# A change to a kernel

A Trainium2 kernel in raw Bass. Each change is traced through the code before it is run; then its result is given, and at the end why.

## The inputs

From the reference program:

~~~python
D_MODEL = 1024
BATCH = 1
SEQ = 128
DEPTH = 1
DEC_BATCH = 1
DEC_SEQ = 1024
PAST_LEN = 128
GRID_W = 64
N_DIR = 2
N_DN_HEADS = 8
DN_HEAD_DIM = 128
D_DN = N_DN_HEADS * DN_HEAD_DIM
D_RG = 1024
N_RG_BLOCKS = 8
RG_BLOCK = D_RG // N_RG_BLOCKS
D_MIX = D_DN + D_RG
CONV_W = 4
CONV_PAD_L = 2
CONV_PAD_R = CONV_W - 1 - CONV_PAD_L
CHUNK = 64
RG_C = 8.0
EPS = 1e-6
OFF_Z = 3 * D_DN
OFF_B = 4 * D_DN
OFF_A = OFF_B + N_DIR * N_DN_HEADS
OFF_RX = OFF_A + N_DIR * N_DN_HEADS
OFF_RG = OFF_RX + D_RG
D_IN = OFF_RG + D_RG
kernel_name = 'hybrid_deltanet_rglru_diffusion_step'
_drawn_inputs = setup_inputs
def setup_inputs(seed: int = 0) -> dict:
    key = jax.random.key(seed)
    ks = jax.random.split(key, 23)
    f32 = jnp.float32
    nrm = lambda k, shape, s: s * jax.random.normal(k, shape, f32)
    L = DEPTH
    dt = jnp.exp(jax.random.uniform(ks[14], (L, N_DIR, N_DN_HEADS), f32, math.log(1e-3), math.log(1e-1)))
    u = jax.random.uniform(ks[22], (L, N_DIR, D_RG), f32, 0.9, 0.999)
    log_sig = jnp.log(u) / RG_C
    return {
        'x_prompt': nrm(ks[0], (BATCH, SEQ, D_MODEL), 1.0),
        'x_sample': nrm(ks[1], (DEC_BATCH, DEC_SEQ, D_MODEL), 1.0),
        'state_delta': nrm(ks[2], (DEC_BATCH, L, N_DIR, N_DN_HEADS, DN_HEAD_DIM, DN_HEAD_DIM), 0.3),
        'state_rglru': nrm(ks[3], (DEC_BATCH, L, N_DIR, D_RG), 0.5),
        'c': nrm(ks[4], (DEC_BATCH, D_MODEL), 1.0),
        'c_ctx': nrm(ks[5], (D_MODEL,), 1.0),
        'ada_w': nrm(ks[6], (L, D_MODEL, 3 * D_MODEL), D_MODEL ** -0.5),
        'ada_b': nrm(ks[7], (L, 3 * D_MODEL), 0.02),
        'pre_norm_w': 1.0 + nrm(ks[8], (L, D_MODEL), 0.02),
        'post_norm_w': 1.0 + nrm(ks[9], (L, D_MODEL), 0.02),
        'w_in': nrm(ks[10], (L, D_MODEL, D_IN), D_MODEL ** -0.5),
        'w_out': nrm(ks[11], (L, D_MIX, D_MODEL), D_MIX ** -0.5),
        'dn_conv_w': nrm(ks[12], (L, CONV_W, 3 * D_DN), CONV_W ** -0.5),
        'dn_a_log': jnp.log(jax.random.uniform(ks[13], (L, N_DIR, N_DN_HEADS), f32, 1.0, 16.0)),
        'dn_dt_bias': dt + jnp.log(-jnp.expm1(-dt)),
        'dn_norm_w': 1.0 + nrm(ks[15], (L, DN_HEAD_DIM), 0.02),
        'rg_conv_w': nrm(ks[16], (L, CONV_W, D_RG), CONV_W ** -0.5),
        'rg_conv_b': nrm(ks[17], (L, D_RG), 0.01),
        'rg_w_r': nrm(ks[18], (L, N_DIR, N_RG_BLOCKS, RG_BLOCK, RG_BLOCK), RG_BLOCK ** -0.5),
        'rg_b_r': nrm(ks[19], (L, N_DIR, D_RG), 0.01),
        'rg_w_i': nrm(ks[20], (L, N_DIR, N_RG_BLOCKS, RG_BLOCK, RG_BLOCK), RG_BLOCK ** -0.5),
        'rg_b_i': nrm(ks[21], (L, N_DIR, D_RG), 0.01),
        'rg_lam': log_sig - jnp.log(-jnp.expm1(log_sig)),
    }
def setup_inputs(seed=0):
    import zlib
    import numpy as np
    out = dict(_drawn_inputs(seed))
    spreads = {}
    factors = {'state_delta': 4.599,
     'state_rglru': 5.957,
     'post_norm_w': 15.892,
     'dn_norm_w': 27.297,
     'rg_conv_b': 3.656,
     'rg_b_r': 44.057,
     'rg_b_i': 8.0}
    for name, (base, spread) in spreads.items():
        noise = np.random.default_rng([zlib.crc32(name.encode()), seed]).standard_normal(out[name].shape)
        drawn = base * np.exp(spread * noise) if base else spread * noise
        out[name] = __import__('jax').numpy.asarray(drawn.astype(out[name].dtype))
    for name, factor in factors.items():
        out[name] = (out[name] * factor).astype(out[name].dtype)
    return out
~~~

## The kernel

This version passes the check below. Parts that the changes do not touch are left out, as marked.

~~~python
import math
from contextlib import ExitStack
import numpy as np
import concourse.bass as bass
from concourse import mybir
ALU = mybir.AluOpType
ACT = mybir.ActivationFunctionType
AX = mybir.AxisListType
F32 = mybir.dt.float32
F32R = mybir.dt.float32r
P = 128
D = 1024
KT = D // P
HEADS = 8
NCH = 9
TOK = NCH * P
GAP = 2
TW = TOK + GAP
RAW = 2 + TW + 1
GROUPS = [(0, 386), (386, 384), (770, 384)]
DIRS = 2
INST = DIRS * NCH
# ... lines 23 to 27 left out
BLK = 32
SQ = BLK * BLK
# ... lines 30 to 33 left out
def col(c):
    return 0 if c == 0 else GAP + P * c
class Count:
    def __init__(self, sem, before, per_head):
        self.sem, self.before, self.per_head = sem, before, per_head
    def at(self, head, n):
        return head * self.per_head + (self.before + n)
    def prev(self, head, n):
        return self.at(head, n - self.per_head)
    def next(self, head, n):
        return self.at(head, n + self.per_head)
class Chain:
    def __init__(self, engine, sem):
        self.engine, self.sem, self.n = engine, sem, 0
# ... lines 48 to 59 left out
def hybrid_layer(nc, x_prompt, x_sample, state_delta, state_rglru, c, c_ctx, ada_w, ada_b, pre_norm_w,
# ... lines 61 to 64 left out
    with ctx:
        def sem(name):
            return ctx.enter_context(nc.semaphore(name))
        sizes = {
            "hT": KT * TW, "w": 2 * KT * P, "w_hi": 2 * KT * P, "hT_hi": KT * TW,
            "raw": 2 * RAW, "kq": 2 * TW, "vT": TW, "xf": TW, "decay": 2 * TOK,
            "nmat": 2 * TOK, "ktok": TOK, "vtok": TOK, "sub": 3 * SQ, "sub_tmp": 256, "Z": INST * P,
# ... lines 72 to 78 stand in the diff
        FIRST = sizes["hT"] + sizes["w"] + sizes["w_hi"]
        with ExitStack() as plain:
            hT, w_raw, w_hi = (plain.enter_context(nc.sbuf_tensor(n, [P, sizes[of]], kind))
                               for n, of, kind in (("hT", "hT", F32), ("w_raw", "w", F32), ("w_hi", "w_hi", F32R)))
# ... lines 83 to 92 left out
        at, off = {}, 0
# ... lines 94 to 96 left out
        def view(name, start=0, n=None):
            n = sizes[name] - start if n is None else n
            return arena[:, at[name] - FIRST + start:at[name] - FIRST + start + n]
# ... lines 100 to 103 left out
        raw = view("raw").rearrange("p (j t) -> p j t", j=2)
        kq = view("kq").rearrange("p (j t) -> p j t", j=2)
        kT, qT = kq[:, 0], kq[:, 1]
        vT = view("vT")
        xf = view("xf")
        decay = view("decay").rearrange("p (m i) -> p m i", i=P)
        nmat = view("nmat").rearrange("p (m i) -> p m i", i=P)
        ktok = view("ktok").rearrange("p (c d) -> p c d", d=P)
        vtok = view("vtok").rearrange("p (c d) -> p c d", d=P)
        sub = [view("sub", i * SQ, SQ) for i in range(3)]
        block_in, block_T = (s.rearrange("p (m c) -> p m c", c=BLK) for s in (sub[0], sub[2]))
        Z = view("Z").rearrange("p (m i) -> p m i", i=P)
        Zt = view("Zt").rearrange("p (m i) -> p m i", i=P)
        Qb = view("sub", SQ, 2 * 3 * 64).rearrange("p (b m i) -> p b m i", b=2, i=64)
        def pair_cols(t, m, odd):
            return t[:, m].rearrange("p (b t c) -> p b t c", t=2, c=BLK)[:, :, odd]
        sz, sg = view("sz"), view("sg")
        RA, RB, RC, RH = (view("rg", i * TW, TW) for i in range(4))
        rhs_v, vt, vd, S_new = (view("sub", 2 * SQ + 2 * P * i, 2 * P).rearrange("p (d v) -> p d v", d=2) for i in range(4))
# ... lines 123 to 128 stand in the diff
            spare += n
            return arena[:, spare - FIRST - n:spare - FIRST]
        tri = before_heads(2 * P).rearrange("p (d i) -> p d i", d=2)
        mask32 = view("mask32", 0, 4).rearrange("p (d b) -> p d b", d=2)
        mask64 = view("mask32", 4, 2)
        colsA, colsB = view("colsA"), view("colsB")
        ones = before_heads(P)
        ba = before_heads(NCH * 32).rearrange("p (c n) -> p c n", n=32)
        cols = {n: view(n).rearrange("p (c n) -> p c n", n=16) for n in ("cum", "beta", "eG", "edec", "gl")}
        cols["tot"] = before_heads(NCH * 16).rearrange("p (c n) -> p c n", n=16)
        o_tok = RA[:, 0:TOK].rearrange("p (c d) -> p c d", d=P)
        hc = view("head_cols")
        small = before_heads(88)
# ... lines 142 to 148 stand in the diff
        hcc = {n: hc[:, 100 + i * 10:100 + i * 10 + NCH]
               for i, n in enumerate(("ssk", "ssq", "rk2", "rkinv", "sso", "rstd", "epsq"))}
        st_rg = hc[:, 244:260].rearrange("p (d b) -> p d b", b=8)
# ... lines 152 to 169 left out
        square_out = view("rg", 3 * TW, D)
        base[0] = at["kq"]
        baT, G_rows = early(TW), early(2 * TOK).rearrange("p (d t) -> p d t", d=2)
# ... lines 173 to 178 left out
        banks = [ctx.enter_context(nc.psum_tensor(f"bank{i}", [P, 512], F32)) for i in range(8)]
        scr_G = nc.dram_tensor("scr_G", (DIRS, HEADS, TOK), F32, kind="Internal").ap()
        scr_o = nc.dram_tensor("scr_o", (2 * HEADS, P, TOK), F32, kind="Internal").ap()
# ... lines 182 to 200 left out
        w_hi_made = Count(sem("w_hi_made"), 9, 6)
        w_lo_made = Count(sem("w_lo_made"), 9, 6)
        projected = Count(sem("projected"), 24, 18)
# ... lines 204 to 211 stand in the diff
        S_in = Count(sem("S_in"), 0, 2)
        wg_in = Count(sem("wg_in"), 0, 4)
        head_cols_made = Count(sem("head_cols_made"), 0, 4)
        masked = Count(sem("masked"), 0, 2)
        decay_exped = Count(sem("decay_exped"), 0, INST)
# ... lines 217 to 288 left out
        def _(sp):
            sp.dma_start(rowsA[0:96, :], dn_conv_w[0].rearrange("j (t p) -> (j t) p", p=P)).then_inc(rows_in, 16)
            sp.dma_start(rowsA[96:128, :], rg_conv_w[0].rearrange("j (t p) -> (j t) p", p=P)).then_inc(rows_in, 16)
            for first, src in ((B_C, c_ctx.rearrange("(k p) -> k p", p=P)), (B_C + 8, c[0].rearrange("(k p) -> k p", p=P)),
# ... lines 293 to 299 left out
                sp.dma_start(rowsB[first:first + src.shape[0], :], src).then_inc(rows_in, 16)
# ... lines 301 to 323 left out
            def load_w(slot, src):
                sp.dma_start(w_raw[:, slot], src).then_inc(w_loaded[slot].sem, 16)
# ... lines 326 to 337 left out
            def load_rows(head):
                for d in range(DIRS):
                    sp.dma_start(g_rows[:, d], scr_G[d, bd(head, 1), :].to_broadcast([P, TOK])).then_inc(decay_in.sem, 16)
# ... lines 341 to 344 left out
            def load_gates(head):
                for n, src in enumerate((rg_w_r[0, 0], rg_w_r[0, 1], rg_w_i[0, 0], rg_w_i[0, 1])):
                    sp.dma_start(wg[:, n], src[bd(head, 1)].rearrange("a k j -> (a k) j")).then_inc(wg_in.sem, 16)
# ... lines 348 to 362 left out
            def loads_a(b):
                load_tile(4, b)
                load_tile(5, b)
                sp.wait_ge(unblocked.sem, unblocked.next(b, 2))
# ... lines 367 to 426 left out
        def _(gp):
            own = Chain(gp, g_own)
            own(gp.memset(ident, 0.0))
            own(gp.affine_select(out=ident, in_=ident, compare_op=ALU.not_equal, fill=1.0, base=0,
                                 pattern=[[-1, P]], channel_multiplier=1))
            own(gp.memset(tri, 1.0))
            own(gp.affine_select(out=tri[:, 0], in_=tri[:, 0], compare_op=ALU.is_ge, fill=0.0, base=0,
                                 pattern=[[1, P]], channel_multiplier=-1))
# ... lines 435 to 440 stand in the diff
                    r = 2 * b + 1 - d
                    own(gp.memset(mask32[BLK * r:BLK * r + BLK, d, b:b + 1], 1.0))
            own(gp.memset(mask64[64:P, 0:1], 1.0))
# ... lines 444 to 448 left out
            own(gp.memset(sub[0], 0.0))
# ... lines 450 to 456 left out
            runs = [(0, 0, P), (P, P + GAP, TOK - P)]
            def head_col(n, to, head):
                gp.tensor_copy(hcv[to], chv[n][:, bd(head, 1)].rearrange("p a d c -> p (a d) c")).then_inc(head_cols_made.sem, 1)
            def masks(b):
                gp.wait_ge(decay_in.sem, decay_in.next(b, 2) * 16)
# ... lines 462 to 466 left out
            def phase_a(b):
# ... lines 468 to 470 left out
                gp.wait_ge(decay_exped.sem, decay_exped.next(b, INST))
                own(gp.tensor_tensor(clear_mark, ident[:, 0:1], ident[:, 0:1], ALU.mult))
# ... lines 473 to 514 left out
        def _(pe):
            pe.wait_ge(consts_made, 1)
            pe.wait_ge(rows_in, 16 * 11)
            pe.transpose(banks[6][:, 0:P], rowsA, ident).then_inc(cols_turned, 1)
            pe.transpose(banks[7][:, 0:B_ROWS], rowsB[0:B_ROWS, :], ident[0:B_ROWS, 0:B_ROWS]).then_inc(cols_turned, 1)
            pe.wait_ge(silu_c_made, 1)
            for n in range(NCH):
                pe.wait_ge(x_normed, n + 1)
                for half in range(2):
                    if n:
                        pe.wait_ge((h_made_v, h_made_a)[half], 4 * n)
                    for k in range(4):
                        mm = pe.transpose(banks[6 + half][:, P * k:P * k + P],
                                          x_in[:, n % 2, P * (4 * half + k):P * (4 * half + k) + P], ident)
                    mm.then_inc(x_turned, 1)
                if n < KT:
                    pe.wait_ge(ada_in[n], 16)
                    for j in range(6):
                        mm = pe.matmul(banks[j][0:2, :], silu_c[:, :, n], adaw[:, n, 512 * j:512 * j + 512],
                                       start=(n == 0), stop=(n == KT - 1))
                        if n == KT - 1:
                            mm.then_inc(ada_done, 1)
            pe.wait_ge(h_made_v, 4 * NCH)
            for m in range(16):
                pe.wait_ge(mod_row_made, m // 4 + 1)
                mm = pe.transpose(banks[6][:, 2 * m:2 * m + 2], mod_row[0:2, P * m:P * m + P], ident[0:2, 0:2])
            mm.then_inc(mod_turned, 1)
# ... lines 542 to 547 left out
            for g, (o, n) in enumerate(GROUPS):
                pe.wait_ge(h_lo_made, KT * (2 + g) + 1)
                for k in range(KT):
                    mm = split_product(banks[5 + g][:, 0:n], k == 0, k == KT - 1, 1, k, slice(o, o + n))
                if g == 2:
                    mm.then_inc(ba_done, 1)
            def project_first(tile):
                pe.wait_ge(w_lo_made.sem, tile + 2)
                for g, (o, w) in enumerate(GROUPS):
# ... lines 557 to 559 left out
                    for k in range(KT):
                        mm = split_product(banks[n % 2][:, 0:w], k == 0, k == KT - 1, tile % 2, k, slice(o, o + w))
                    mm.then_inc(projected.sem, 1)
            def project(first, count, b):
                for u in range(first, first + count):
# ... lines 565 to 568 left out
                    if k == 0:
                        if n < 2:
                            pe.wait_ge(gate_tanh.sem, gate_tanh.at(b, 11 + n))
                        elif n >= 16:
                            pe.wait_ge(gate_tanh.sem, gate_tanh.next(b, n - 14))
# ... lines 574 to 576 left out
                    mm = split_product(proj_bank(n)[:, 0:w], k == 0, k == KT - 1, j % 2, k, slice(o, o + w))
                    if k == KT - 1:
                        mm.then_inc(projected.sem, 1)
            project_first(0)
            pe.wait_ge(baT_made, 3)
            for ch in range(NCH):
                mm = pe.transpose(banks[2][:, 32 * ch:32 * ch + 32], baT[0:32, col(ch):col(ch) + P], ident[0:32, 0:32])
            mm.then_inc(ba_turned, 1)
# ... lines 585 to 593 left out
            for d in range(DIRS):
                if d == 1:
                    pe.wait_ge(G_taken, 2)
                for ch in range(NCH):
                    mm = pe.matmul(banks[row_banks[d][ch // 4]][0:8, P * (ch % 4):P * (ch % 4) + P],
                                   g[:, ch, 8 * d:8 * d + 8], tri[:, d], start=True, stop=True)
                    if ch % 4 == 3 or ch == NCH - 1:
# ... lines 601 to 612 stand in the diff
                    for i in range(3):
                        mm = pe.transpose(banks[5 + n][:, P * i:P * i + P], o_tok[:, 3 * n + i], ident)
                    mm.then_inc(o_turned.sem, 1)
            def gate(i, b):
# ... lines 617 to 619 left out
                else:
                    pe.wait_ge(gate_tanh.sem, gate_tanh.next(b, i - 1))
                pe.matmul(banks[i % 2][:, 0:n], wg[:, 2 * of_input + d], xf[:, o:o + n], start=True, stop=True)\
                  .then_inc(gated.sem, 1)
            def phase_a(b, first=False):
                pe.wait_ge(silued.sem, silued.at(b, 3))
                if first:
                    pe.wait_ge(G_taken, 8)
# ... lines 628 to 641 stand in the diff
                                       kT[:, col(ch):col(ch) + P], kq[:, :, col(ch):col(ch) + P], start=True, stop=True)
                    mm.then_inc(scored.sem, 1)
                    if f == 2:
                        project(51, 5, b)
# ... lines 646 to 658 stand in the diff
                for i in range(3):
# ... lines 660 to 666 stand in the diff
                    if g >= 2:
                        pe.wait_ge(Q_taken.sem, Q_taken.at(b, 6 * level + g - 1))
                    elif level:
# ... lines 670 to 675 left out
                    for i in range(3):
                        m = 3 * g + i
                        cols_in = Zt[:, m, 64 * d:64 * d + 64] if level else pair_cols(Zt, m, d)
                        mm = pe.matmul(bank[:, 64 * i:64 * i + 64], nmat[:, m], cols_in, start=True, stop=True)
                    mm.then_inc(Q_done.sem, 1)
                def join32(g):
                    bank, d = 3 if g % 2 == 0 else 6, 0 if g < 3 else 1
# ... lines 683 to 687 left out
                    for i in range(3):
                        pe.matmul(banks[bank][:, 64 * i:64 * i + 64], Z[:, 3 * g + i], Qb[:, g % 2, i], start=True, stop=True)
                    for i in range(3):
                        mm = pe.matmul(banks[bank + 1][0:64, 64 * i:64 * i + 64], Qb[:, g % 2, i],
                                       pair_cols(Z, 3 * g + i, 1 - d), start=True, stop=True)
                    mm.then_inc(dZ_done.sem, 1)
                def join64(g):
                    bank = banks[3 if g % 2 == 0 else 6]
# ... lines 696 to 698 left out
                    r, to = (hi, lo) if g < 3 else (lo, hi)
                    for i in range(3):
                        mm = pe.matmul(bank[to, 64 * i:64 * i + 64], Qb[:, g % 2, i], Z[:, 3 * g + i, r], start=True, stop=True)
                    mm.then_inc(dZ_done.sem, 1)
# ... lines 703 to 772 left out
            pe.transpose(banks[7][0:16, 0:P], hc[:, 244:260], ident).then_inc(states_turned, 1)
            def out_tile(buf, n, first=False):
# ... lines 775 to 778 left out
                for half in range(2):
                    for k in range(16):
# ... lines 781 to 784 left out
                        for i, (a, b) in enumerate(((ot_hi, wo_hi), (ot_hi, wo_lo), (ot_lo, wo_hi))):
                            mm = pe.matmul(banks[2 * buf + half][:, :], a[:, buf, kk], b[:, k, cc],
                                           start=(k == 0 and i == 0), stop=(k == 15 and i == 2))
                mm.then_inc(y_done, 1)
# ... lines 789 to 795 left out
        def _(act):
# ... lines 797 to 799 left out
            def x_tile(buf, n):
# ... lines 801 to 805 left out
                act.activation(square_out, x_in[:, buf], ACT.Square, accum_out=x_ss[:, buf:buf + 1]).then_inc(x_squared, 1)
# ... lines 807 to 809 left out
                first = 0 if isinstance(n, int) and n == 0 else GAP + P * n
                for k in range(4):
                    act.activation(hT[:, 4 + k, bd(first, P)], banks[7][:, P * k:P * k + P], ACT.Copy).then_inc(h_made_a, 1)
# ... lines 813 to 821 left out
            def high_w(slot, loaded):
                act.wait_ge(w_loaded[slot].sem, loaded)
                act.activation(w_hi[:, slot], w_raw[:, slot], ACT.Copy).then_inc(w_hi_made.sem, 1)
            act.wait_ge(consts_made, 1)
            act.activation(hT_hi[:, :, P:P + GAP], hT[:, :, P:P + GAP], ACT.Copy).then_inc(h_hi_made, 1)
            for n, (s, o, w) in enumerate(SEGMENTS):
# ... lines 828 to 832 left out
                for k in range(KT):
# ... lines 834 to 837 left out
                    act.activation(hT_hi[:, k, o:o + w], hT[:, k, o:o + w], ACT.Copy).then_inc(h_hi_made, 1)
# ... lines 839 to 841 left out
            def take_first(n):
                o, w = GROUPS[n % 3]
                act.wait_ge(projected.sem, n + 1)
                act.activation(raw[:, n // 3 % 2, 2 + o:2 + o + w], banks[n % 2][:, 0:w], ACT.Copy).then_inc(proj_taken.sem, 1)
            def take_projection(n, b):
# ... lines 847 to 849 left out
                if j < 4:
                    if g == 0:
                        act.wait_ge(conv_done.sem, conv_done.at(b, j + 1))
                    act.activation(raw[:, j % 2, 2 + o:2 + o + w], proj_bank(n)[:, 0:w], ACT.Copy).then_inc(proj_taken.sem, 1)
                else:
# ... lines 855 to 858 left out
                    act.activation((sz, sg)[j - 4][:, o:o + w], proj_bank(n)[:, 0:w], ACT.Copy).then_inc(proj_taken.sem, 1)
# ... lines 860 to 881 left out
            for to, src in ((kT, RA), (qT, RB)):
                act.activation(to, src, ACT.Silu, scale=2.0).then_inc(silued.sem, 1)
            for n in range(9, 12):
# ... lines 885 to 890 stand in the diff
                                   accum_out=hcc["sso"][:, ch:ch + 1]).then_inc(o_squared.sem, 1)
            def take_gate(i, b):
                d, of_input, (o, n) = i // 6, i % 6 // 3, GROUPS[i % 3]
                to, bias = (RC, bi_h) if of_input else (RA, br_h)
                act.wait_ge(gated.sem, gated.at(b, i + 1))
                act.activation(to[:, o:o + n], banks[i % 2][:, 0:n], ACT.Tanh, scale=0.5, bias=bias[:, d:d + 1])\
# ... lines 897 to 902 left out
            def decay_squared(d, b):
                act.wait_ge(rg_t_made.sem, rg_t_made.at(b, 3 * d + 2))
                act.activation(RC, RA, ACT.Square).then_inc(rg_t_made.sem, 1)
# ... lines 906 to 908 left out
            def phase_a(b, first=False):
                for n in range(3):
                    act.wait_ge(turned.sem, turned.next(b, n + 1))
# ... lines 912 to 921 stand in the diff
                take_projection(6, b)
                act.wait_ge(head_cols_made.sem, head_cols_made.next(b, 1))
                if not first:
                    act.wait_ge(stepped.sem, stepped.at(b, 18))
                for d in range(DIRS):
                    act.wait_ge(masked.sem, masked.next(b, d + 1))
                    for ch in range(NCH):
                        m = NCH * d + ch
                        act.activation(decay[:, m], Zt[:, m], ACT.Exp, bias=hcv["ncum"][:, d, ch:ch + 1])\
# ... lines 931 to 933 left out
                act.wait_ge(ss_done.sem, ss_done.next(b, 1))
                act.activation(hcc["rkinv"], hcc["ssk"], ACT.Sqrt).then_inc(rk_root.sem, 1)
                if not first:
                    act.wait_ge(o_meaned.sem, o_meaned.at(b, 1))
                    act.activation(hcc["rstd"], hcc["rstd"], ACT.Sqrt).then_inc(o_rooted.sem, 1)
# ... lines 939 to 942 left out
                act.wait_ge(rk_root.sem, rk_root.next(b, 1))
                for n in range(3):
                    act.wait_ge(turned.sem, turned.next(b, 3 + n + 1))
                    for i in range(3):
                        c1 = 3 * n + i
                        act.activation(vtok[:, c1], banks[2 + n][:, P * i:P * i + P], ACT.Copy,
                                       scale=hcc["rkinv"][:, c1:c1 + 1]).then_inc(turn_taken.sem, 1)
                take_projection(11, b)
                high_w(1, w_loaded[1].at(b, 3) * 16)
                for n in (12, 13):
# ... lines 953 to 966 stand in the diff
                    act.wait_ge(oz_stored.sem, oz_stored.at(b, 1) * 16)
                for i in range(3):
                    first_gate(i, b)
                first_decay(b)
                take_projection(16, b)
                act.wait_ge(Zt_cleared.sem, Zt_cleared.next(b, 1))
                for d in range(DIRS):
                    src = block_T if d else block_in
                    act.wait_ge(unblocked.sem, unblocked.next(b, d + 1))
                    if d:
                        take_projection(17, b)
                    for q in range(4):
                        r = slice(BLK * q, BLK * q + BLK)
                        act.activation(Zt[r, NCH * d:NCH * d + NCH, r], src[r, NCH * d:NCH * d + NCH, :], ACT.Copy)\
                           .then_inc(Zt_placed.sem, 1)
            def joins(b, last=False):
                def take_joined(level, g):
                    act.wait_ge(dZ_done.sem, dZ_done.at(b, 6 * level + g + 1))
                    m = slice(3 * g, 3 * g + 3)
                    if level:
                        ps = banks[3 + 3 * (g % 2)][:, 0:3 * 64].rearrange("p (m i) -> p m i", i=64)
                        r, cc = (slice(0, 64), slice(64, P)) if g < 3 else (slice(64, P), slice(0, 64))
                        act.activation(Z[r, m, cc], ps[r], ACT.Copy).then_inc(dZ_taken.sem, 1)
                        return
                    for to, bank, below in ((Zt, 3, g < 3), (Z, 4, g >= 3)):
                        ps = banks[bank + 3 * (g % 2)][:, 0:3 * 64].rearrange("p (m i) -> p m i", i=64)
                        for n in (0, 1):
                            r, cc = (2 * n + 1, 2 * n) if below else (2 * n, 2 * n + 1)
                            r, cc, bc = (slice(BLK * i, BLK * i + BLK) for i in (r, cc, n))
                            act.activation(to[r, m, cc], ps[r if to is Zt else bc, :, bc], ACT.Copy).then_inc(dZ_taken.sem, 1)
# ... lines 997 to 1026 left out
            def scan(b, last=False):
                done = [0, 0]
                for step in range(NCH):
                    chunk = (step, step if step == 0 else NCH - step)
                    for to, scale in ((vd, "Pdec"), (vt, "Pk")):
                        if to is vd and step == NCH - 1:
                            continue
                        for d in range(DIRS):
                            act.wait_ge(solved.sem, solved.at(b, 2 * step + d + 1))
                            c1 = slice(chunk[d], chunk[d] + 1)
                            act.activation(to[:, d], banks[2 + d][:, P:2 * P], ACT.Copy, scale=hcv[scale][:, d, c1])\
# ... lines 1038 to 1045 left out
                    if step == 3:
                        for x in (sz, sg):
                            act.activation(x, x, ACT.Silu).then_inc(silued.sem, 1)
# ... lines 1049 to 1054 left out
                if not last:
                    act.wait_ge(conv_done.sem, conv_done.at(b, 1))
                    act.wait_ge(KS_done.sem, KS_done.at(b, 16))
                    act.activation(kT, k_conv, ACT.Silu, scale=2.0).then_inc(silued.sem, 1)
                    take_projection(5, b)
# ... lines 1060 to 1065 stand in the diff
                o, n = GROUPS[i]
                act.wait_ge(gated.sem, gated.next(b, i + 1))
                act.activation(RA[:, o:o + n], banks[i % 2][:, 0:n], ACT.Tanh, scale=0.5, bias=br_h[:, 0:1])\
                   .then_inc(gate_tanh.sem, 1)
            def first_decay(b):
                act.wait_ge(gate_tanh.sem, gate_tanh.next(b, 3))
                act.activation(RB, RA, ACT.Tanh, scale=nc8_h[:, 0:1], bias=nc8_h[:, 0:1]).then_inc(rg_t_made.sem, 1)
                act.wait_ge(rg_t_made.sem, rg_t_made.next(b, 1))
                act.activation(RA, RA, ACT.Exp, scale=c8_h[:, 0:1], bias=c8_h[:, 0:1]).then_inc(rg_t_made.sem, 1)
                act.wait_ge(rg_t_made.sem, rg_t_made.next(b, 2))
                act.activation(RC, RA, ACT.Square).then_inc(rg_t_made.sem, 1)
            phase_a(-1, first=True)
# ... lines 1078 to 1084 left out
            act.activation(hcc["rstd"], hcc["rstd"], ACT.Sqrt).then_inc(o_rooted.sem, 1)
            def high_part(buf, n, loaded):
# ... lines 1087 to 1089 left out
                act.activation(ot_hi[:, buf], ot[:, buf], ACT.Copy).then_inc(ot_hi_made, 1)
            def y_tile(buf, n):
                act.wait_ge(y_done, n + 1)
                for half in range(2):
                    if not (isinstance(n, int) and n == 0 and half == 0):
                        act.wait_ge(y_squared, 2 * n + half)
                    act.activation(y_junk[:, 512 * half:512 * half + 512], banks[2 * buf + half][:, :], ACT.Square,
                                   accum_out=y_ss[:, 4 * buf + half:4 * buf + half + 1]).then_inc(y_squared, 1)
# ... lines 1098 to 1101 left out
            for k in range(16):
# ... lines 1103 to 1105 left out
                act.activation(wo_hi[:, k], wo[:, k], ACT.Copy).then_inc(wo_hi_made, 1)
# ... lines 1107 to 1118 left out
        def _(dve):
# ... lines 1120 to 1134 left out
            def x_tile(buf, n, loaded):
# ... lines 1136 to 1146 left out
                first = 0 if prompt else GAP + P * n
                for k in range(4):
                    dve.tensor_copy(hT[:, k, bd(first, P)], banks[6][:, P * k:P * k + P]).then_inc(h_made_v, 1)
# ... lines 1150 to 1270 left out
            def rg_piece(what, d, b):
                if what == "u":
                    dve.wait_ge(rg_t_made.sem, rg_t_made.at(b, 3 * d + 3))
                    dve.scalar_tensor_tensor(RB, RC, 1.0, RB, ALU.add, ALU.mult).then_inc(rg_u_made.sem, 1)
                elif what == "ix":
                    dve.wait_ge(gate_tanh.sem, gate_tanh.at(b, 6 * d + 6))
                    dve.scalar_tensor_tensor(RC, RC, 1.0, xf, ALU.add, ALU.mult).then_inc(rg_ix_made.sem, 1)
                elif what == "bx":
                    dve.wait_ge(rg_ix_made.sem, rg_ix_made.at(b, d + 1))
                    dve.wait_ge(rg_root.sem, rg_root.at(b, d + 1))
                    dve.tensor_tensor(RB, RB, RC, ALU.mult).then_inc(rg_bx_made.sem, 1)
                elif what == "scan":
                    dve.wait_ge(rg_bx_made.sem, rg_bx_made.at(b, d + 1))
                    out = RC if d else RH
                    way = (lambda a: a[:, P - 1::-1], lambda a: a[:, TW - 1:P + GAP - 1:-1]) if d else \
                        (lambda a: a[:, prompt], lambda a: a[:, sample])
                    for run, first in zip(way, (0.0, colsB[:, bd(B_ST + 8 * d + b, 1)])):
                        dve.tensor_tensor_scan(run(out), run(RA), run(RB), first, ALU.mult, ALU.add)\
# ... lines 1289 to 1292 left out
                elif what == "sum":
                    dve.wait_ge(rg_scanned.sem, rg_scanned.at(b, 6))
                    dve.tensor_tensor(RH, RH, RC, ALU.add).then_inc(rg_out_made.sem, 1)
                else:
                    dve.wait_ge(rg_out_made.sem, rg_out_made.at(b, 1))
                    dve.wait_ge(silued.sem, silued.at(b, 2))
                    dve.tensor_tensor(RH, RH, sg, ALU.mult).then_inc(rg_out_made.sem, 1)
            def norm_o(b):
                dve.wait_ge(o_rooted.sem, o_rooted.at(b, 1))
                own(dve.reciprocal(hcc["rstd"], hcc["rstd"]))
                dve.tensor_tensor(o_tok, o_tok, hcc["rstd"].unsqueeze(2).to_broadcast([P, NCH, P]), ALU.mult)\
                   .then_inc(o_normed.sem, 1)
            def mean_o(b):
                dve.wait_ge(o_squared.sem, o_squared.at(b, NCH))
                dve.scalar_tensor_tensor(hcc["rstd"], hcc["sso"], 1.0 / P, hcc["epsq"], ALU.mult, ALU.add)\
                   .then_inc(o_meaned.sem, 1)
            def gate_o(b):
                for n, a, to, z0, w in ((0, 0, 0, 0, P), (0, P, P, P + GAP, 2 * P), (1, 0, 3 * P, 3 * P + GAP, 3 * P),
                                        (2, 0, 6 * P, 6 * P + GAP, 3 * P)):
                    dve.wait_ge(o_turned.sem, o_turned.at(b, n + 1))
                    dve.scalar_tensor_tensor(oz[:, to:to + w], banks[5 + n][:, a:a + w], colsB[:, B_NW:B_NW + 1],
                                             sz[:, z0:z0 + w], ALU.mult, ALU.mult).then_inc(oz_made.sem, 1)
            def phase_a(b, first=False):
                dve.wait_ge(proj_taken.sem, proj_taken.at(b, 6))
                for t in range(4):
# ... lines 1318 to 1324 stand in the diff
                                      hcc["rk2"].unsqueeze(1).to_broadcast([P, DIRS, NCH]), ALU.mult))
                own.later(dve.tensor_scalar(neg_Pk, hcv["Pk"], -1.0, None, ALU.mult))
                dve.tensor_tensor(hcv["Pdec"], hcv["Pk"], chv["edec"][:, bd(b + 1, 1)].rearrange("p a d c -> p (a d) c"),
                                  ALU.mult).then_inc(ss_done.sem, 1)
                low_w(1, w_lo_made.at(b, 4))
                own.settle()
                for f, bank in enumerate(SCORE_BANKS):
                    dve.wait_ge(scored.sem, scored.next(b, f + 1))
                    n = 2 if f < 4 else 1
                    ps = banks[bank][:, 0:2 * P * n].rearrange("p (c j t) -> p c j t", j=2, t=P)
                    cs = slice(2 * f, 2 * f + n)
                    for d in range(DIRS):
                        for i in range(n):
                            m = NCH * d + 2 * f + i
                            dve.wait_ge(decay_exped.sem, decay_exped.next(b, m + 1))
                            dve.scalar_tensor_tensor(nmat[:, m], ps[:, i, 0], neg_Pk[:, d, 2 * f + i:2 * f + i + 1],
                                                     decay[:, m], ALU.mult, ALU.mult).then_inc(scores_taken.sem, 1)
                    dve.wait_ge(scores_taken.sem, scores_taken.next(b, 6 * f + 2 * n))
                    for d in range(DIRS):
                        dve.tensor_tensor(dview[:, d, cs], ps[:, :, 1], dview[:, d, cs], ALU.mult).then_inc(scores_taken.sem, 1)
                dve.wait_ge(scores_taken.sem, scores_taken.next(b, 28))
                if not first:
                    norm_o(b)
                low_w(0, w_lo_made.at(b, 5))
                for q in range(4):
                    r = slice(BLK * q, BLK * q + BLK)
                    own.later(dve.tensor_copy(block_in[r, 0:NCH, :], nmat[r, 0:NCH, r]))
                    own.later(dve.transpose(block_in[r, NCH:INST, :], nmat[r, NCH:INST, r]))
                own.settle()
                own(dve.transpose(sub[1].rearrange("p (c r) -> p c r", c=BLK), sub[0].rearrange("p (m c) -> p c m", c=BLK)))
                own(dve.memset(sub[1][:, 0:SQ:BLK + 1], 1.0))
# ... lines 1356 to 1365 left out
                if not first:
                    dve.wait_ge(prompt_S_stored.sem, prompt_S_stored.at(b, 1) * 16)
                dve.transpose(sub[0].rearrange("p (m b) -> p b m", b=BLK), X.rearrange("p a b -> p b a"))\
                   .then_inc(unblocked.sem, 1)
                dve.transpose(sub[2].rearrange("p (m a) -> p a m", a=BLK), X).then_inc(unblocked.sem, 1)
                dve.wait_ge(unblocked.sem, unblocked.next(b, 2))
# ... lines 1372 to 1379 left out
            def joins(b, last=False):
                for slot in range(12):
# ... lines 1382 to 1385 left out
                    ps = banks[2 + 3 * (g % 2)][:, 0:3 * 64].rearrange("p (m i) -> p m i", i=64)
                    if slot < 6:
                        blocks = mask32[:, g // 3].unsqueeze(1).unsqueeze(3).to_broadcast([P, 3, 2, BLK])
                        dve.tensor_tensor(Qb[:, g % 2].rearrange("p m (b c) -> p m b c", c=BLK),
                                          ps.rearrange("p m (b c) -> p m b c", c=BLK), blocks, ALU.mult)\
                           .then_inc(Q_taken.sem, 1)
                    else:
                        dve.tensor_scalar(Qb[:, g % 2], ps, mask64[:, g // 3:g // 3 + 1], None, ALU.mult)\
                           .then_inc(Q_taken.sem, 1)
                    if slot == 1:
                        place_Z(1)
# ... lines 1397 to 1403 stand in the diff
                        continue
                    if slot in K_TAP_AT:
                        if slot == 5:
# ... lines 1407 to 1411 left out
            def scan(b, last=False):
# ... lines 1413 to 1433 left out
                for step in range(NCH):
                    chunk = (step, step if step == 0 else NCH - step)
                    if step:
                        for d in range(DIRS):
                            dve.wait_ge(KS_done.sem, KS_done.at(b, 2 * step - 2 + d + 1))
                            c1 = slice(chunk[d], chunk[d] + 1)
                            dve.scalar_tensor_tensor(rhs_v[:, d], banks[2 + d][:, 0:P], hcv["negeG"][:, d, c1],
                                                     vtok[:, chunk[d]], ALU.mult, ALU.add).then_inc(rhs_made.sem, 1)
                        for d in range(DIRS):
                            ch, c1 = chunk[d], slice(chunk[d], chunk[d] + 1)
# ... lines 1444 to 1447 left out
                            else:
                                if d == 0:
                                    dve.wait_ge(o_made.sem, o_made.at(b, 2 * step - 1))
                                dve.scalar_tensor_tensor(o_tok[:, ch], banks[6 + d][:, 0:P], hcv["negeG"][:, d, c1],
                                                         o_tok[:, ch], ALU.mult, ALU.add).then_inc(qS_taken.sem, 1)
# ... lines 1453 to 1461 left out
                    if step < NCH - 1:
                        for d in range(DIRS):
# ... lines 1464 to 1468 left out
                            ch = chunk[d]
                            dve.scalar_tensor_tensor(S[:, d], S[:, d], hcv["gl"][:, d, ch:ch + 1], banks[4 + d][:, 0:P],
                                                     ALU.mult, ALU.add).then_inc(S_made.sem, 1)
                    for d in range(DIRS):
                        ch = chunk[d]
# ... lines 1474 to 1495 left out
            def y_tile(buf, n, s):
                first = isinstance(n, int) and n < 2
# ... lines 1498 to 1570 left out
~~~

## The check

Each version is built for the chip and then run in the instruction-level simulator with its race detector on. The run must end, and the outputs must be finite and agree with the reference within bounds. A version can fail by a data race, a semaphore race, a deadlock, NaN or inf, wrong values, a read of memory that it has not written, or a refusal by the build. The simulator fills memory that was never written with NaN and refuses most reads of bytes that still belong to an earlier tile.

## Change 1, to the kernel above

~~~diff
--- before.py
+++ after.py
@@ -72,7 +72,7 @@
             "Zt": INST * P, "sz": TW, "sg": TW, "rg": 4 * TW,
             "wg": 4 * P, "mask32": 6, "colsA": P, "colsB": P, "cum": NCH * 16,
             "beta": NCH * 16, "eG": NCH * 16, "edec": NCH * 16, "gl": NCH * 16,
-            "ident": P, "head_cols": 280, "neg_Pk": INST,
+            "ident": P, "one": 1, "head_cols": 280, "neg_Pk": INST,
         }
         total = sum(sizes.values())
         W_WORDS, OT_WORDS = 2 * HEADS * D, 2 * 2 * HEADS * P
@@ -123,6 +123,7 @@
         S = view("sub_tmp").rearrange("p (d v) -> p d v", d=2)
         wg = view("wg").rearrange("p (n j) -> p n j", n=4)
         ident = view("ident")
+        one = view("one")
         spare = at["rg"] + 2 * TW
         def before_heads(n):
             nonlocal spare
@@ -142,7 +143,7 @@
         assert spare <= at["rg"] + 4 * TW
         oz = RC[:, 0:TOK]
         k_conv, q_conv, v_conv = vT, view("nmat", 0, TW), RB
-        k_squares, q_squares, o_squares = view("sub", SQ, TOK), RH[:, 0:TOK], RC[:, 0:TOK]
+        k_squares, q_squares, o_squares = view("nmat", 0, TW), RH, RC[:, 0:TOK]
         hcv = {n: hc[:, i * 20:i * 20 + INST].rearrange("p (d c) -> p d c", d=2)
                for i, n in enumerate(("ncum", "negeG", "Pk", "Pdec", "gl"))}
         neg_Pk = view("neg_Pk").rearrange("p (d c) -> p d c", d=2)
@@ -204,8 +205,9 @@
         proj_taken = Count(sem("proj_taken"), 24, 18)
         conv_done = Count(sem("conv_done"), 4, 4)
         silued = Count(sem("silued"), 3, 5)
-        turned = Count(sem("turned"), 0, 9)
-        turn_taken = Count(sem("turn_taken"), 0, 30)
+        turned = Count(sem("turned"), 0, 8)
+        turn_taken = Count(sem("turn_taken"), 0, 14)
+        kq_squared = Count(sem("kq_squared"), 0, 2)
         ss_done = Count(sem("ss_done"), 0, 2)
         rk_root = Count(sem("rk_root"), 0, 1)
         decay_in = Count(sem("decay_in"), 0, 2)
@@ -435,6 +437,7 @@
             own(gp.affine_select(out=tri[:, 1], in_=tri[:, 1], compare_op=ALU.is_ge, fill=0.0, base=0,
                                  pattern=[[-1, P]], channel_multiplier=1))
             own(gp.memset(ones, 1.0))
+            own(gp.memset(one, 1.0))
             own(gp.memset(view("mask32"), 0.0))
             for d in range(DIRS):
                 for b in range(2):
@@ -601,12 +604,18 @@
                         mm.then_inc(Grow_done, 1)
             project_first(2)
             project_first(3)
-            def turn(src, to):
+            def turn(src, to, squares=None):
                 for n, bank in enumerate(to):
                     for i in range(3):
                         ch = 3 * n + i
                         mm = pe.transpose(banks[bank][:, P * i:P * i + P], src[:, col(ch):col(ch) + P], ident)
+                    if squares is not None and n == 2:
+                        mm = sum_squares(squares, banks[bank][:, 3 * P:3 * P + NCH])
                     mm.then_inc(turned.sem, 1)
+            def sum_squares(squares, out):
+                for ch in range(NCH):
+                    mm = pe.matmul(out[:, ch:ch + 1], squares[:, col(ch):col(ch) + P], one, start=True, stop=True)
+                return mm
             def turn_o(b):
                 pe.wait_ge(o_normed.sem, o_normed.at(b, 1))
                 for n in range(3):
@@ -628,14 +637,15 @@
                 else:
                     pe.wait_ge(vnew_made.sem, vnew_made.at(b, 34))
                     pe.wait_ge(S_made.sem, S_made.at(b, 16))
-                turn(kT, (2, 3, 4))
+                pe.wait_ge(kq_squared.sem, kq_squared.next(b, 1))
+                turn(kT, (2, 3, 4), vT if first else k_squares)
                 project(48, 3, b)
                 pe.wait_ge(silued.sem, silued.at(b, 4))
                 if not first:
                     pe.wait_ge(o_made.sem, o_made.at(b, 17))
                 for f, bank in enumerate(SCORE_BANKS):
                     if f >= 3:
-                        pe.wait_ge(turn_taken.sem, turn_taken.next(b, (4, 8)[f - 3]))
+                        pe.wait_ge(turn_taken.sem, turn_taken.next(b, f - 2))
                     for i in range(2 if f < 4 else 1):
                         ch = 2 * f + i
                         mm = pe.matmul(banks[bank][:, 2 * P * i:2 * P * i + 2 * P].rearrange("p (j t) -> p j t", j=2),
@@ -646,13 +656,14 @@
                 project(56, 32, b)
                 pe.wait_ge(silued.sem, silued.at(b, 5))
                 pe.wait_ge(scores_taken.sem, scores_taken.next(b, 28))
-                pe.wait_ge(turn_taken.sem, turn_taken.next(b, 12))
+                pe.wait_ge(turn_taken.sem, turn_taken.next(b, 4))
                 turn(v_conv, (2, 3, 4))
                 if not first:
                     turn_o(b)
                 project(88, 24, b)
-                pe.wait_ge(turn_taken.sem, turn_taken.next(b, 21))
-                turn(qT, (2, 3, 4))
+                pe.wait_ge(turn_taken.sem, turn_taken.next(b, 13))
+                pe.wait_ge(kq_squared.sem, kq_squared.next(b, 2))
+                sum_squares(q_squares, banks[2][:, 0:NCH]).then_inc(turned.sem, 1)
                 project(112, 16, b)
                 pe.wait_ge(wg_in.sem, wg_in.next(b, 4) * 16)
                 pe.wait_ge(conv_done.sem, conv_done.at(b, 3))
@@ -660,7 +671,7 @@
                     gate(i, b)
                 project(128, 16, b)
             def joins(b, last=False):
-                pe.wait_ge(turn_taken.sem, turn_taken.at(b, 30))
+                pe.wait_ge(turn_taken.sem, turn_taken.at(b, 14))
                 pe.wait_ge(oz_made.sem, oz_made.prev(b, 4))
                 def q_products(level, g):
                     bank = banks[2 if g % 2 == 0 else 5]
@@ -885,6 +896,8 @@
                 take_first(n)
             high_w(0, 48)
             act.wait_ge(grounds_made, 1)
+            act.wait_ge(silued.sem, 1)
+            act.activation(vT, kT, ACT.Square).then_inc(kq_squared.sem, 1)
             def square_o(chunks, b):
                 for ch in chunks:
                     act.activation(o_squares[:, P * ch:P * ch + P], o_tok[:, ch], ACT.Square,
@@ -912,10 +925,7 @@
                     ps = banks[2 + n]
                     act.activation(ktok[:, 3 * n:3 * n + 3], ps[:, 0:3 * P].rearrange("p (c d) -> p c d", d=P),
                                    ACT.Copy).then_inc(turn_taken.sem, 1)
-                    for i in range(3):
-                        c1 = 3 * n + i
-                        act.activation(k_squares[:, P * c1:P * c1 + P], ps[:, P * i:P * i + P], ACT.Square,
-                                       accum_out=hcc["ssk"][:, c1:c1 + 1]).then_inc(turn_taken.sem, 1)
+                act.activation(hcc["ssk"], banks[4][:, 3 * P:3 * P + NCH], ACT.Copy).then_inc(turn_taken.sem, 1)
                 high_w(1, (w_loaded[1].at(b, 2) if not first else 4) * 16)
                 act.wait_ge(conv_done.sem, conv_done.at(b, 4))
                 act.activation(v_conv, v_conv, ACT.Silu, scale=2.0).then_inc(silued.sem, 1)
@@ -953,14 +963,11 @@
                     take_projection(n, b)
                 if not first:
                     act.wait_ge(rg_stored.sem, rg_stored.at(b, 2) * 16)
-                for n in range(3):
-                    act.wait_ge(turned.sem, turned.next(b, 6 + n + 1))
-                    for i in range(3):
-                        c1 = 3 * n + i
-                        act.activation(q_squares[:, P * c1:P * c1 + P], banks[2 + n][:, P * i:P * i + P], ACT.Square,
-                                       accum_out=hcc["ssq"][:, c1:c1 + 1]).then_inc(turn_taken.sem, 1)
+                act.activation(q_squares, qT, ACT.Square).then_inc(kq_squared.sem, 1)
                 for n in (14, 15):
                     take_projection(n, b)
+                act.wait_ge(turned.sem, turned.next(b, 7))
+                act.activation(hcc["ssq"], banks[2][:, 0:NCH], ACT.Copy).then_inc(turn_taken.sem, 1)
                 act.wait_ge(head_cols_made.sem, head_cols_made.next(b, 4))
                 if not first:
                     act.wait_ge(o_turned.sem, o_turned.at(b, 3))
@@ -1060,6 +1067,8 @@
                     act.wait_ge(conv_done.sem, conv_done.at(b, 2))
                     act.wait_ge(qS_done.sem, qS_done.at(b, 16))
                     act.activation(qT, q_conv, ACT.Silu, scale=2.0).then_inc(silued.sem, 1)
+                    act.wait_ge(silued.sem, silued.at(b, 4))
+                    act.activation(k_squares, kT, ACT.Square).then_inc(kq_squared.sem, 1)
                 act.wait_ge(o_made.sem, o_made.at(b, 17))
                 square_o((2, 7, 1, 8), b)
             def first_gate(i, b):
@@ -1318,7 +1327,7 @@
                     conv(3, v_conv, b + 1, t)
                 if not first:
                     mean_o(b)
-                dve.wait_ge(turn_taken.sem, turn_taken.next(b, 12))
+                dve.wait_ge(turn_taken.sem, turn_taken.next(b, 4))
                 own(dve.tensor_scalar(hcc["ssk"], hcc["ssk"], EPS, None, ALU.add))
                 own(dve.reciprocal(hcc["rk2"], hcc["ssk"]))
                 own(dve.tensor_tensor(hcv["Pk"], chv["beta"][:, bd(b + 1, 1)].rearrange("p a d c -> p (a d) c"),
@@ -1397,7 +1406,7 @@
                     if slot in RG_AT:
                         rg_piece(*RG_AT[slot], b)
                     if slot == 10:
-                        dve.wait_ge(turn_taken.sem, turn_taken.at(b, 30))
+                        dve.wait_ge(turn_taken.sem, turn_taken.at(b, 14))
                         dve.tensor_scalar(hcc["epsq"], hcc["ssq"], P * EPS, P * EPS * EPS, ALU.mult, ALU.add)\
                            .then_inc(ss_done.sem, 1)
                     if last:
~~~

### Trace

1. The hunks in order.
- Sizes: one word, `"one": 1`, goes between `ident` and `head_cols`.
- `one = view("one")` is a [128,1] F32 view.
- `k_squares` moves from `sub` to `view("nmat", 0, TW)`, which are also the bytes of `q_conv`. `q_squares` becomes the whole of `RH`.
- Counts: `turned` 9 to 8 per head, `turn_taken` 30 to 14, new `kq_squared` with 2.
- GpSimd sets `one` to 1.0.
- PE: `turn` takes `squares`; new `sum_squares`. The waits on `turn_taken` are renumbered, `kq_squared` waits are added, and the q transposes become one sum into `banks[2][:, 0:9]`.
- PE `joins` waits for `turn_taken.at(b, 14)`.
- ACT: a prologue Square of `kT` into `vT`. In `phase_a` one copy of bank 4 columns 384..392 into `ssk` replaces nine accumulating Squares. A Square of `qT` and a copy into `ssq` replace the other nine. In `scan`, a Square of `kT` goes into `k_squares`.
- DVE: two `turn_taken` waits become 4 and 14.

2. Space. The dictionary now sums to 53183 words: 13328 up to FIRST plus 39855 in the arena. That is 212732 bytes, against about 212,800. So about 100 bytes remain. The arena's own 159420 bytes round up to 159424 at 32 bytes, as the former 159416 did. How the allocations are stacked in lines 83 to 92 is left out, but one word does not reach the limit on these figures.

3. Operands of the new matmul. The stationary is `squares[:, col(ch):col(ch) + P]`, [128 features, 128 tokens]; the moving is `one`, [128,1]; the output is [128,1] in one bank, F32. The result is the sum over features for each token, the same quantity that `accum_out` gave from the transposed tile. Columns 384 to 392 of bank 4 lie beyond the three 128-column transposes and inside 512. Each product has `start=True`, so it overwrites its own column and nothing accumulates afterwards. The bit clearing that the Trainium skill's PSUM page describes leaves data alone, so the transposes in bank 4 survive. Values are sound.

4. Who writes `one` before the first read? `own(gp.memset(one, 1.0))` stands among the constants, and PE begins with `pe.wait_ge(consts_made, 1)`. The line that raises `consts_made` is left out; the neighbouring `ones` and masks stand in the same chain.

5. Is `vT` free in the prologue? `base[0] = at["kq"]` puts `baT` at kq words 0..1153 and `G_rows` at 1154..3457. Hence `G_rows` covers `qT` and then `vT`. The ACT write of `qT` overlaps both directions, the last two words of `qT` being the start of d=1. Its guard is in the left-out lines 860 to 881; the new Square comes later on ACT and after `grounds_made`. `act.wait_ge(silued.sem, 1)` covers the read of `kT`. No fault can be shown here.

6. `k_squares` against `q_conv` in nmat. In `scan`, `qT` is made from `q_conv`, then `act.wait_ge(silued.sem, silued.at(b, 4))` waits for that read to finish, and for `kT` at count 3. Then the Square writes nmat. PE waits for `kq_squared.next(b, 1)` before reading. DVE writes `nmat[:, m]` only after `scored`, which PE raises after the sums in program order. The Trainium skill's TensorE page states that matmuls complete in order, so the overwrite is ordered.

7. `kq_squared` by hand: prologue 1, q of the first phase 2, scan of head 0 makes 3. `next(-1,1)` = 1, `next(-1,2)` = 2, `next(0,1)` = 3. Consistent.

8. `turn_taken` by hand: k copies 3, `ssk` 1, v copies 9, `ssq` 1, total 14. PE waits: score f=3 at 1 (first bank taken), f=4 at 2, v at 4, q at 13, joins at 14. All agree, and DVE's 4 and 14 too.

9. In the first phase, is `qT` complete when ACT squares it? ACT has waited for `turned` 4 to 6, which PE raises after `pe.wait_ge(silued.sem, silued.at(b, 5))`, value 3 for b=-1. That count includes the `qT` increment of 2. The chain closes it.

10. `turned` by hand. `turn(kT, (2, 3, 4), ...)` runs n = 0, 1, 2. At n=2 `mm` is replaced by the last sum, and `mm.then_inc(turned.sem, 1)` still fires once: 3. `turn(v_conv, ...)` passes no squares: 3. `sum_squares(q_squares, ...).then_inc(turned.sem, 1)`: 1. The total is 7, while the declaration is `Count(sem("turned"), 0, 8)`. Could an eighth stand in left-out lines? The former version printed 3+3+3 = 9, equal to its constant, so no hidden increment was counted there. The q wait, `turned.next(b, 7)`, also names the seventh as the last.

11. Effect in the first phase, b=-1: `next(-1, n)` = -8 + 8 + n = n. The waits are 1, 2, 3, then 4, 5, 6, then 7. PE gives exactly 7. Nothing stalls.

12. Effect in the next phase, b=0: `next(0, n)` = 8 + n. The semaphore starts at 7. PE's k turn raises it to 8, 9, 10. ACT waits for 9 (met), 10 (met), then 11 for n=2. `turned` 11 would be the first v bank. Can PE reach that?
- Its score waits `turn_taken.next(0, 1)` = 15 and `next(0, 2)` = 16 are met by ACT's first two copies (14 + 2).
- Before `turn(v_conv, ...)` stands `pe.wait_ge(silued.sem, silued.at(b, 5))`. That increment is ACT's `act.activation(v_conv, v_conv, ACT.Silu, ...)`, later on ACT than the wait for 11.
- PE also waits for `turn_taken.next(0, 4)` = 18, while ACT has given 16.
So ACT waits on PE and PE on ACT. No other printed line raises `turned`.

13. Remaining place: `q_squares` on all of `RH` is now written without waiting for the q turn. `rg_stored` still guards it for later heads. In the first phase the two extra words lie inside the rg area, and the guards of the early users there are partly left out. Nothing printed turns this into a race.

14. Weighing. The arithmetic, space and new overlays hold on the printed lines. The per-head constant of `turned` is one too large, and the first phase masks it because its base is zero. In the second phase ACT's wait for 11 meets a semaphore that stops at 10 on every schedule. The forecast is a deadlock; the smaller possibility is a race at an overlay in the first phase whose guard is unseen.

Verdict before the run: it deadlocks (chance of passing: 3 in 100).

### Result

The version deadlocked.

~~~text
DeadlockException: Deadlock detected!
simulate(): machine quiescent with 46 timeline(s) still parked — deadlock:
  core 0 I-2363: parked on SemWait { wait: SyncWait { sync_type: semaphore, id: 159, ant_name: Some("proj_taken"), wait_mode: sem_ge_reg, wait_value: None, wait_reg: Some("PE_tmp_2360") }, receive_overhead_ns: 29 }
  core 0 I-2380: par
~~~

## Trying a fix

Steps 10 to 12 found this fault. I-2363 waits for `proj_taken` (id 159, register PE_tmp_2360), likely in `project`, behind the ACT stalled at `turned` 11; the message is cut before naming that wait. The per-head constant must equal the seven increments; shifting waits would mend less.

~~~diff
--- before.py
+++ after.py
@@ -206,5 +206,5 @@
         conv_done = Count(sem("conv_done"), 4, 4)
         silued = Count(sem("silued"), 3, 5)
-        turned = Count(sem("turned"), 0, 8)
+        turned = Count(sem("turned"), 0, 7)
         turn_taken = Count(sem("turn_taken"), 0, 14)
         kq_squared = Count(sem("kq_squared"), 0, 2)
~~~

With 7, the next phase waits for 8, 9, 10 after the k turns, 11 to 13 after the v turns and 14 after the q sum, exactly what PE supplies for every head. `turn_taken` at 14 and `kq_squared` at 2 already match. Space is unchanged. The remaining risk is a later race the stall hid, at `k_squares` in `nmat` or `q_squares` in `RH`; their printed guards order them, so a pass is likely. Chance of passing: 88 in 100.

The patched version passed the check.

The pass confirms that seven increments a phase agree with the waits; the patched version was not run on a chip. The patch cures the cycle, adds no order and gives up nothing of the change; no other printed place needs mending. The forecast's "their printed guards order them" says too much: as step 13 notes, guards of early users of the `rg` area are partly left out. Placing the message's wait in `project` also rests on left-out lines.

## Why change 1 failed

The rule comes from the code's `at`, `head * self.per_head + (self.before + n)`: the per-head constant has to equal the increments made per head. Before the change nine increments stood against a constant of 9, so every phase began at its own base. A chip would be harmed too: the Trainium skill's page on debugging hangs lists an unsatisfiable set of semaphore waits as a cause of a hang.

The trace in hindsight. The trace's forecast of a deadlock was right. Step 10 decided it by counting increments against the declared constant, and step 12 carried the excess to the second phase. Recounted, the 53183 words of step 2 and the 14 of step 8 hold. Step 12 lists two waits before the v turn but passes over `project(56, 32, b)`, which precedes both; the cycle is the same. The patched version passes, which bears out that no hidden eighth increment existed and shows, for the simulator, that the doubts in steps 2, 4, 5 and 13 about left-out lines hid no fault the check could find.

To carry over. When a change adds, removes or merges increments of a semaphore with a per-iteration base, recount the increments of one whole iteration against the declared constant and then test the second iteration, since a zero base hides the error in the first.
